# A change to a kernel

A Trainium2 kernel in Tile. Each change is traced through the code before it is run; then its result is given, and at the end why.

## The reference

~~~python
import math
import jax, jax.numpy as jnp
from jax import lax
import numpy as np
D_MODEL = 1024
BATCH = 1
SEQ = 256
DEPTH = 1
DEC_BATCH = 1
DEC_SEQ = 2048
PAST_LEN = 512
GRID_W = 64
N_HEADS = 4
HEAD_DIM = 64
V_DIM = 2 * HEAD_DIM
ATTN_WIDTH = N_HEADS * V_DIM
QK_WIDTH = N_HEADS * 2 * HEAD_DIM
N_FOUR_GROUPS = 4
FOUR_GROUP = 128
FOUR_WIDTH = N_FOUR_GROUPS * FOUR_GROUP
PROJ_WIDTH = 2 * QK_WIDTH + ATTN_WIDTH + FOUR_WIDTH
MIX_WIDTH = ATTN_WIDTH + FOUR_WIDTH
D_FF = 4 * D_MODEL
ROPE_BASE = 10000.0
ROPE_AXIS_DIM = HEAD_DIM // 2
Q_BLOCK = 128
EPS = 1e-6
kernel_name = "hybrid_diffattn_fnet_prefix_dit_step"
def rms_norm(x, g):
    xf = x.astype(jnp.float32)
    y = xf * lax.rsqrt(jnp.mean(xf * xf, axis=-1, keepdims=True) + EPS)
    return (y * g.astype(jnp.float32)).astype(x.dtype)
def adaln(cvec, w_mod, b_mod):
    m = jax.nn.silu(cvec) @ w_mod + b_mod
    return jnp.split(m[:, None, :], 6, axis=-1)
def rope_tables(n):
    rows = n // GRID_W
    row = jnp.broadcast_to(jnp.arange(rows)[:, None], (rows, GRID_W)).reshape(n).astype(jnp.float32)
    col = jnp.broadcast_to(jnp.arange(GRID_W)[None, :], (rows, GRID_W)).reshape(n).astype(jnp.float32)
    inv = ROPE_BASE ** (-jnp.arange(0, ROPE_AXIS_DIM, 2, dtype=jnp.float32) / ROPE_AXIS_DIM)
    ang_r = (row[:, None] * inv)[:, None, None, :]
    ang_c = (col[:, None] * inv)[:, None, None, :]
    return jnp.cos(ang_r), jnp.sin(ang_r), jnp.cos(ang_c), jnp.sin(ang_c)
def rotate_half_pairs(x, cos, sin):
    x1, x2 = jnp.split(x, 2, axis=-1)
    cos = cos.astype(x.dtype)
    sin = sin.astype(x.dtype)
    return jnp.concatenate([x1 * cos - x2 * sin, x2 * cos + x1 * sin], axis=-1)
def apply_axial_rope(x, tables):
    cos_r, sin_r, cos_c, sin_c = tables
    xr, xc = jnp.split(x, 2, axis=-1)
    return jnp.concatenate([rotate_half_pairs(xr, cos_r, sin_r), rotate_half_pairs(xc, cos_c, sin_c)], axis=-1)
def project(h, w_in, q_g, k_g):
    b, n, _ = h.shape
    p = h @ w_in
    q, k, v, f = jnp.split(p, [QK_WIDTH, 2 * QK_WIDTH, 2 * QK_WIDTH + ATTN_WIDTH], axis=-1)
    q = rms_norm(q.reshape(b, n, N_HEADS, 2, HEAD_DIM), q_g)
    k = rms_norm(k.reshape(b, n, N_HEADS, 2, HEAD_DIM), k_g)
    v = v.reshape(b, n, N_HEADS, V_DIM)
    f = f.reshape(b, n, N_FOUR_GROUPS, FOUR_GROUP)
    return q, k, v, f
def diff_lambda(lq1, lk1, lq2, lk2, lam_init):
    l1 = jnp.exp(jnp.sum(lq1.astype(jnp.float32) * lk1.astype(jnp.float32)))
    l2 = jnp.exp(jnp.sum(lq2.astype(jnp.float32) * lk2.astype(jnp.float32)))
    return l1 - l2 + lam_init
def diff_attention(q, k, v, lam):
    b, nq, h, _, dh = q.shape
    nblk = nq // Q_BLOCK
    scale = 1.0 / math.sqrt(dh)
    qb = q.reshape(b, nblk, Q_BLOCK, h, 2, dh).transpose(1, 0, 2, 3, 4, 5)
    def one_block(qblk):
        s = jnp.einsum('bqhmd,bkhmd->bhmqk', qblk, k).astype(jnp.float32) * scale
        p = jax.nn.softmax(s, axis=-1)
        a = p[:, :, 0] - lam * p[:, :, 1]
        return jnp.einsum('bhqk,bkhe->bqhe', a.astype(v.dtype), v)
    o = lax.map(one_block, qb)
    return o.transpose(1, 0, 2, 3, 4).reshape(b, nq, h, V_DIM)
def fourier_mix(f, w_four):
    b, n, _, _ = f.shape
    spec = jnp.fft.fft2(f.astype(jnp.float32), axes=(1, 3), norm='ortho').real.astype(f.dtype)
    return jnp.einsum('bngc,gce->bnge', spec, w_four).reshape(b, n, FOUR_WIDTH)
def merge(attn, four, subln_g, lam_init, w_out):
    b, n = attn.shape[:2]
    a = rms_norm(attn, subln_g) * (1.0 - lam_init)
    return jnp.concatenate([a.reshape(b, n, ATTN_WIDTH), four], axis=-1) @ w_out
def sq_relu_mlp(h, w1, w2):
    return jnp.square(jax.nn.relu(h @ w1)) @ w2
def setup_inputs(seed: int = 0) -> dict:
    key = jax.random.key(seed)
    ks = jax.random.split(key, 24)
    f32 = jnp.float32
    nrm = lambda k, shape, s: (jax.random.normal(k, shape, f32) * s)
    return {
        'x_prompt': nrm(ks[0], (BATCH, SEQ, D_MODEL), 1.0),
        'x_sample': nrm(ks[1], (DEC_BATCH, DEC_SEQ, D_MODEL), 1.0),
        'c': nrm(ks[2], (DEC_BATCH, D_MODEL), 1.0),
        'cache_k': nrm(ks[3], (DEC_BATCH, DEPTH, PAST_LEN, N_HEADS, 2, HEAD_DIM), 1.0),
        'cache_v': nrm(ks[4], (DEC_BATCH, DEPTH, PAST_LEN, N_HEADS, V_DIM), 1.0),
        'c_ctx': nrm(ks[5], (D_MODEL,), 1.0),
        'w_mod': nrm(ks[6], (DEPTH, D_MODEL, 6 * D_MODEL), 0.5 * D_MODEL ** -0.5),
        'b_mod': nrm(ks[7], (DEPTH, 6 * D_MODEL), 0.02),
        'norm1_g': 1.0 + nrm(ks[8], (DEPTH, D_MODEL), 0.02),
        'w_in': nrm(ks[9], (DEPTH, D_MODEL, PROJ_WIDTH), D_MODEL ** -0.5),
        'q_norm_g': 1.0 + nrm(ks[10], (DEPTH, HEAD_DIM), 0.02),
        'k_norm_g': 1.0 + nrm(ks[11], (DEPTH, HEAD_DIM), 0.02),
        'lambda_q1': nrm(ks[12], (DEPTH, HEAD_DIM), 0.1),
        'lambda_k1': nrm(ks[13], (DEPTH, HEAD_DIM), 0.1),
        'lambda_q2': nrm(ks[14], (DEPTH, HEAD_DIM), 0.1),
        'lambda_k2': nrm(ks[15], (DEPTH, HEAD_DIM), 0.1),
        'subln_g': 1.0 + nrm(ks[16], (DEPTH, V_DIM), 0.02),
        'w_four': nrm(ks[17], (DEPTH, N_FOUR_GROUPS, FOUR_GROUP, FOUR_GROUP), FOUR_GROUP ** -0.5),
        'w_out': nrm(ks[18], (DEPTH, MIX_WIDTH, D_MODEL), MIX_WIDTH ** -0.5),
        'norm2_g': 1.0 + nrm(ks[19], (DEPTH, D_MODEL), 0.02),
        'w1': nrm(ks[20], (DEPTH, D_MODEL, D_FF), D_MODEL ** -0.5),
        'w2': nrm(ks[21], (DEPTH, D_FF, D_MODEL), D_FF ** -0.5),
    }
def reference(x_prompt, x_sample, c, cache_k, cache_v, c_ctx, w_mod, b_mod, norm1_g, w_in,
              q_norm_g, k_norm_g, lambda_q1, lambda_k1, lambda_q2, lambda_k2, subln_g,
              w_four, w_out, norm2_g, w1, w2):
    xp = x_prompt
    xs = x_sample
    tables = rope_tables(xs.shape[1])
    new_k, new_v = [], []
    for l in range(DEPTH):
        lam_init = 0.8 - 0.6 * math.exp(-0.3 * l)
        lam = diff_lambda(lambda_q1[l], lambda_k1[l], lambda_q2[l], lambda_k2[l], lam_init)
        sh1, sc1, g1, sh2, sc2, g2 = adaln(c_ctx[None, :], w_mod[l], b_mod[l])
        h = rms_norm(xp, norm1_g[l]) * (1 + sc1) + sh1
        q, k, v, f = project(h, w_in[l], q_norm_g[l], k_norm_g[l])
        attn = diff_attention(q, k, v, lam)
        mix = merge(attn, fourier_mix(f, w_four[l]), subln_g[l], lam_init, w_out[l])
        xp = xp + g1 * mix
        h = rms_norm(xp, norm2_g[l]) * (1 + sc2) + sh2
        xp = xp + g2 * sq_relu_mlp(h, w1[l], w2[l])
        new_k.append(k)
        new_v.append(v)
        sh1, sc1, g1, sh2, sc2, g2 = adaln(c, w_mod[l], b_mod[l])
        h = rms_norm(xs, norm1_g[l]) * (1 + sc1) + sh1
        q, k, v, f = project(h, w_in[l], q_norm_g[l], k_norm_g[l])
        q = apply_axial_rope(q, tables)
        k = apply_axial_rope(k, tables)
        k_all = jnp.concatenate([cache_k[:, l].astype(k.dtype), k], axis=1)
        v_all = jnp.concatenate([cache_v[:, l].astype(v.dtype), v], axis=1)
        attn = diff_attention(q, k_all, v_all, lam)
        mix = merge(attn, fourier_mix(f, w_four[l]), subln_g[l], lam_init, w_out[l])
        xs = xs + g1 * mix
        h = rms_norm(xs, norm2_g[l]) * (1 + sc2) + sh2
        xs = xs + g2 * sq_relu_mlp(h, w1[l], w2[l])
    new_cache_k = jnp.stack(new_k, axis=1)
    new_cache_v = jnp.stack(new_v, axis=1)
    return (xp, xs, new_cache_k, new_cache_v)
_drawn_inputs = setup_inputs
def setup_inputs(seed=0):
    import zlib
    import numpy as np
    out = dict(_drawn_inputs(seed))
    spreads = {}
    factors = {'cache_k': 4.783,
     'cache_v': 4.024,
     'norm1_g': 3.117,
     'q_norm_g': 8.0,
     'k_norm_g': 2.759,
     'lambda_q1': 8.0,
     'lambda_k1': 3.667,
     'lambda_q2': 64.0,
     'lambda_k2': 8.0,
     'subln_g': 23.943,
     'norm2_g': 6.17}
    for name, (base, spread) in spreads.items():
        noise = np.random.default_rng([zlib.crc32(name.encode()), seed]).standard_normal(out[name].shape)
        drawn = base * np.exp(spread * noise) if base else spread * noise
        out[name] = __import__('jax').numpy.asarray(drawn.astype(out[name].dtype))
    for name, factor in factors.items():
        out[name] = (out[name] * factor).astype(out[name].dtype)
    return out
~~~

## The kernel

This version passes the check below. Parts that the changes do not touch are left out, as marked.

~~~python
import functools
import math
from contextlib import ExitStack
import numpy as np
import concourse.bass as bass
import concourse.tile as tile
from concourse import mybir
from concourse.masks import make_identity
F32 = mybir.dt.float32
F32R = mybir.dt.float32r
AF = mybir.ActivationFunctionType
ALU = mybir.AluOpType
# ... lines 13 to 15 left out
P = 128
D = 1024
KD = D // P
NP = 256
NS = 2048
NT = NP + NS
PAST = 512
H = 4
# ... lines 24 to 27 left out
TSTEP, AVS = 5.2, 6
FULL = (4, 14)
PSCALE = 512 / math.sqrt(256 * 128)
def f32(ap):
    return ap.bitcast(F32)
def body(tc, a, out):
    nc = tc.nc
    ctx = ExitStack()
    with ctx:
        const = ctx.enter_context(tc.tile_pool(name="const", bufs=1))
        dram = ctx.enter_context(tc.tile_pool(name="dram", bufs=1, space=DRAM))
        def cst(name, shape, dt=F32):
            return const.tile(shape, dt, tag=name, name=name)
        def scratch(name, shape):
            return dram.tile(shape, F32, tag=name, name=name)
        fp, fs = scratch("fp", [NP, 512]), scratch("fs", [NS // 2, 512])
        fsum, fdif, frev = (scratch(x, [NS // 2, 512]) for x in ("fsum", "fdif", "frev"))
        vs = scratch("vs", [NS, 512])
        NK = (PAST + NS, NP)
# ... lines 47 to 53 stand in the diff
        gates = [scratch(f"gate{n}", [2, D]) for n in range(2)]
        hop = [[scratch(f"hd{p}_{b}", [P, 4, 384]) for b in range(3)] for p in range(8)]
        tsum = [scratch(f"tsum{k}", [P, 3, 512]) for k in range(16)]
        sop = [[scratch(f"sd{p}_{b}", [P, 16, 384]) for b in range(3)] for p in range(8)]
        ident = cst("ident", [P, P])
        make_identity(nc, ident)
        mhalf = cst("mhalf", [P, 16])
        nc.vector.memset(mhalf, -0.5)
        ones = cst("ones", [P, 1])
        nc.vector.memset(ones, 1.0)
        modc = cst("modc", [P, 48, 2])
        scale1 = cst("scale1", [P, KD, 2])
        scale2 = cst("scale2", [P, KD, 2])
        cols = cst("cols", [P, P])
# ... lines 68 to 74 left out
        def mm3(ps, lh, ll, rh, rl, first, last):
            nc.tensor.matmul(ps, lh, rh, start=first, stop=False)
            nc.tensor.matmul(ps, lh, rl, start=False, stop=False)
            nc.tensor.matmul(ps, ll, rh, start=False, stop=last)
# ... lines 79 to 88 left out
        def setup_cond(pool, pps, rows):
            e = pool.tile([16, P], F32, tag="t2", name="e", bufs=6)
            nc.scalar.activation(e, rows[0:16, :], AF.Exp, scale=-1.0)
# ... lines 92 to 95 left out
            nc.tensor.transpose(pr, rows, ident)
            nc.vector.tensor_copy(cols, pr)
            nc.vector.tensor_scalar_mul(cols[:, 96:97], cols[:, 96:97], 1.0 - LAM_INIT)
        GN = []
        def load_gains(pool):
            shift(pool, 64, "p")
            GN.extend(pool.tile([P, P], F32, tag=f"{x}g", name=f"{x}g", bufs=1) for x in "qk")
            qg, kg = GN
            for t, n in ((qg, "q_norm_g"), (kg, "k_norm_g")):
                nc.gpsimd.dma_start(t[:, 0:64], a[n].partition_broadcast(P).rearrange("p o d -> p (o d)"))
            lq = pool.tile([P, 512], F32, tag="ff", name="lq", bufs=4)[:, 0:256].rearrange("p (n d) -> p n d", d=64)
            for i, n in enumerate(("lambda_q1", "lambda_q2", "lambda_k1", "lambda_k2")):
                nc.gpsimd.dma_start(lq[:, i, :], a[n].partition_broadcast(P).rearrange("p o d -> p (o d)"))
# ... lines 109 to 128 left out
        def mod_bias(gi, pm):
            b = cols[:, 32 + gi * 4:32 + gi * 4 + 4].unsqueeze(2).to_broadcast([P, 4, 2])
            nc.vector.tensor_add(modc[:, gi * 4:gi * 4 + 4, :], pm, b)
        def mod_group(t2, pps, gi, w):
            pr = pps.tile([P, 512], F32, tag="pg", name=f"pr{gi}")
            for k in range(KD):
                nc.tensor.matmul(pr[0:2, :], cols[:, k:k + 9:8], w[k // 2][:, k % 2, :], start=(k == 0), stop=(k == KD - 1))
            r = t2(f"mr{gi}")
            nc.scalar.copy(r[0:2, :], pr[0:2, :])
            pm = pps.tile([P, 4, 2], F32, tag="pm", name=f"pm{gi}")
            for j in range(4):
                nc.tensor.transpose(pm[:, j, :], r[0:2, j * P:(j + 1) * P], ident[0:2, 0:2])
            mod_bias(gi, pm)
        def mod_group_v(t2, sums, gi, w):
            for s in range(2):
                acc = t2(f"macc{gi}_{s}")
                for k in range(KD):
                    wk, sc = w[k // 2][:, k % 2, :], cols[:, 8 * s + k:8 * s + k + 1]
                    if k == 0:
                        nc.vector.tensor_scalar_mul(acc, wk, sc)
                    else:
                        nc.vector.scalar_tensor_tensor(acc, wk, sc, acc, op0=ALU.mult, op1=ALU.add)
                nc.vector.tensor_reduce(sums[:, gi % 4, s, :], acc.rearrange("p (c i) -> p c i", i=32), axis=AX.X, op=ALU.add,
                                        apply_transpose=True)
        FIN = {}
        def quads(t2, nm):
            z = t2(nm)[:, 0:224]
            nc.gpsimd.memset(z, 0.0)
            nc.gpsimd.tensor_add(z[:, 96:128], ident[:, 0:32], ident[:, 32:64])
            for q in (2, 3):
                nc.gpsimd.tensor_add(z[:, 96:128], z[:, 96:128], ident[:, 32 * q:32 * q + 32])
            return z
        def mod_sums(t2, pps, sums, gi):
            z = quads(t2, f"quad{gi}")
            FIN[gi] = pm = pps.tile([P, 4, 2, 4], F32, tag="pm", name=f"pm{gi}")
            for q in range(4):
                nc.tensor.matmul(pm, z[:, 96 - 32 * q:224 - 32 * q], sums[:, :, :, q::4], start=(q == 0), stop=(q == 3))
        def mod_finish(gi):
            nc.vector.tensor_add(modc[:, gi * 4:gi * 4 + 16, :].rearrange("p (g j) s -> p g j s", j=4),
                                 FIN.pop(gi).rearrange("p g s j -> p g j s"),
                                 cols[:, 32 + gi * 4:48 + gi * 4].rearrange("p (g j) -> p g j", j=4).unsqueeze(3).to_broadcast([P, 4, 4, 2]))
        def gate_store(t2, pps, n):
            c0 = (16, 40)[n]
            pr = pps.tile([P, 512], F32, tag="pg", name=f"pgate{n}")
            gr = t2(f"gr{n}")
            nc.tensor.transpose(pr[0:16, 0:P], modc[:, c0:c0 + 8, :].rearrange("p k s -> p (k s)"), ident)
            nc.scalar.copy(gr[0:16, 0:P], pr[0:16, 0:P])
            for s in range(2):
                nc.scalar.dma_start(gates[n][s].rearrange("(k p) -> k p", p=P), gr[s:16:2, 0:P])
        def gate_load(dst, n, s):
            nc.sync.dma_start(dst, gates[n][s:s + 1, :].partition_broadcast(P).rearrange("p o d -> p (o d)"))
        def mk_scale(dst, c0, gcol):
            nc.vector.tensor_scalar_add(dst, modc[:, c0:c0 + KD, :], 1.0)
            nc.vector.tensor_mul(dst, dst, cols[:, gcol:gcol + KD].unsqueeze(2).to_broadcast([P, KD, 2]))
        NRS = []
        def norm_sq(pool, xt, nm):
            junk = pool.tile([P, D], mybir.dt.bfloat16, tag="nsq", name=f"nsq{nm}", bufs=1)
            ss = pool.tile([P, 1], F32, tag="nss", name=f"nss{nm}")
            nc.scalar.activation(junk, xt, AF.Square, accum_out=ss)
            nc.vector.tensor_scalar(ss, ss, 1.0 / D, EPS, op0=ALU.mult, op1=ALU.add)
            rs = pool.tile([P, 1], F32, tag="nrs", name=f"nrs{nm}")
# ... lines 190 to 193 left out
        def norm(pool, xt, nm, dst=None):
            norm_sq(pool, xt, nm)
            norm_scale(xt, dst)
        def mod_T(pool, pps, xn, scale, shift0, s, nm, bufs=1):
            hT = pool.tile([P, KD, P], F32, tag="hT", name=f"hT{nm}", bufs=bufs)
            for b in range(2):
                pt = pps.tile([P, 4, P], F32, tag="pt", name=f"pt{nm}_{b}")
# ... lines 201 to 209 left out
        with ExitStack() as c1:
            p1 = c1.enter_context(tc.tile_pool(name="p1", bufs=2))
            wp = c1.enter_context(tc.tile_pool(name="p1w", bufs=1))
            pp = c1.enter_context(tc.tile_pool(name="p1p", bufs=2, space=PSUM))
            pps = c1.enter_context(tc.tile_pool(name="p0p", bufs=1, space=PSUM))
# ... lines 215 to 218 left out
            def t2r(nm):
                return po.tile([P, 512], F32R, tag="t2r", name=nm, bufs=6)
            X, HH, PJ, RS, QK = {}, {}, {}, {}, {}
# ... lines 222 to 239 left out
            def squares(i, m):
                if m == 0:
                    RS[i] = (p1.tile([P, 16], F32, tag="qss", name=f"qss{i}"), p1.tile([P, 16], F32, tag="qrs", name=f"qrs{i}"))
                ss, rs = RS[i]
# ... lines 244 to 293 left out
            def head_T(src, nm):
                pt = pp.tile([P, 4, P], F32, tag="pt", name=f"pt{nm}")
# ... lines 296 to 383 left out
            with tc.manual_schedule():
                with tc.tile_pool(name="p0r", bufs=3) as rows, tc.tile_pool(name="p0m", bufs=KD - 3, side="right") as more:
                    rw = load_cond(p1)
                    wm = []
                    for k in range(KD):
                        wm.append((rows if k < 3 else more).tile([P, 2048], F32, tag="row", name=f"wm{k}"))
# ... lines 390 to 395 left out
                    pt0 = [pp.tile([P, 4, P], F32, tag="pt", name=f"pta0_{b}") for b in range(2)]
# ... lines 397 to 415 left out
                W = {(g, x): [(wp if g == 2 else wr).tile([P, 512], F32R, tag=f"w{x}{g}_{k}", name=f"w{x}{g}_{k}") for k in range(KD)]
                     for g in (1, 0, 3, 2) for x in "hl"}
                wh, wl = ([W[g, x] for g in range(4)] for x in "hl")
                with tc.tile_pool(name="p0h", bufs=6, reuse_waits="tile") as halves:
                    wraw = []
                    def w_half(n):
                        k, h = divmod(n, 2)
                        wraw.append(halves.tile([P, 1024], F32, tag="half", name=f"win{k}_{h}"))
# ... lines 424 to 436 left out
                    pm = pps.tile([P, 10, 2], F32, tag="pg", name="pm10")
                    pq = pps.tile([P, 2, 6], F32, tag="pm", name="pm6")
# ... lines 439 to 496 left out
                            pt1[b] = pp.tile([P, 4, P], F32, tag="pt", name=f"pta1_{b}")
# ... lines 498 to 501 left out
                po = c1.enter_context(tc.tile_pool(name="p1o", bufs=2, reuse_waits="tile"))
# ... lines 503 to 550 left out
            V = nc.vector
# ... lines 552 to 633 left out
        with ExitStack() as c2:
# ... lines 635 to 638 left out
            pp = c2.enter_context(tc.tile_pool(name="f_p", bufs=2, space=PSUM, reuse_waits="tile"))
            ys = [yp.tile([P, NS], F32, tag=f"ys{g}", name=f"ys{g}") for g in range(4)]
            cw = []
            def yT(dst, g, A, B, w, mirror_dst, parity=False):
# ... lines 643 to 653 left out
                def go():
# ... lines 655 to 660 left out
                    V = nc.gpsimd if g == 3 else nc.vector
# ... lines 662 to 723 left out
            REV = {}
            def reverse(n, t):
                d, T = DD[n], n // P // 2
# ... lines 727 to 730 left out
            def even_odd(n, t):
                if (n, t) not in REV:
                    reverse(n, t)
                d, T, ps = DD[n], n // P // 2, REV.pop((n, t))
# ... lines 735 to 762 left out
            with tc.manual_schedule():
# ... lines 764 to 783 left out
                A = [None] * 4
# ... lines 785 to 798 left out
                for g in range(4):
# ... lines 800 to 802 left out
                    B = evac(pa, 1, 512, f"o{g}_1")
# ... lines 804 to 835 left out
        WOUT, LASTO, MIX0 = [], [], []
        c3o = ExitStack()
        with ExitStack() as c3_:
            aks = [kv_even.enter_context(tc.tile_pool(name="a_ke", bufs=1, side="right", reuse_waits="tile")),
                   c3_.enter_context(tc.tile_pool(name="a_ko", bufs=1, side="right", reuse_waits="tile"))]
# ... lines 841 to 848 left out
            def PRO():
                return pPO.tile([P, 512], F32, tag="po", name="po")
            class Head:
                def __init__(self, s, h):
# ... lines 853 to 856 left out
                    self.tok0 = (NP, 0)[s] // P
                    self.hc = slice(h * P, h * P + P)
                def load_k(self):
                    ak = self.ak = kp if self.s else aks[self.h % 2]
                    self.KS = []
                    for m in range(2):
                        t = ak.tile([P, self.nk], F32R, tag=f"KS{m}_{self.s}", name=f"KS{m}{self.nm}")
                        nc.sync.dma_start(f32(t), kd[self.s][self.h, m])
                        self.KS.append(t)
                def load_v(self):
                    s, h, ak = self.s, self.h, self.ak
                    self.V = ak.tile([P, self.nkt, 2, P], F32R, tag=f"V_{s}", name=f"V{self.nm}")
                    nc.sync.dma_start(f32(self.V), vd[s][h])
                    self.vf = {}
                    if not s:
                        for kb in FULL:
                            t = ak.tile([P, 2, P], F32, tag=f"vf{kb}", name=f"vf{kb}{self.nm}")
                            r = (kb - 4) * P
                            nc.sync.dma_start(t, vs[r:r + 2 * P, self.hc].rearrange("(t p) e -> p t e", p=P))
# ... lines 876 to 878 left out
            class Group:
                def __init__(self, hd, g):
                    self.hd, self.g, self.nm = hd, g, f"{hd.nm}_{g}"
                    self.S, self.mx, self.sm, self.p0, self.p1, self.tot = {}, {}, {}, {}, {}, {}
                    self.pt, self.A = {}, {}
                    self.po, self.half = None, []
                    self.nmul = 0
                    self.edge = 20 * g - 1 if hd.h == hd.s == 0 and g < 2 else None
                    self.last = hd.h == H - 1 and g == NS // 256 - 1
                    self.drain = hd.h == H - 1 and g == NS // 256 - 2
                def qload(self):
                    self.Q = at.tile([P, 2, 2, 256], F32R, tag="Q", name=f"Q{self.nm}", bufs=3)
                    nc.sync.dma_start(f32(self.Q), qd[self.hd.s][self.hd.h, self.g])
                    if self.nm == "s0_0":
                        shift(at, 128, "a")
                    self.op = aks[0] if self.last else at
                    self.s0e = self.op.tile([P, 2], F32, tag="s0e", name=f"s0e{self.nm}", bufs=1 if self.last else 6)
                def bank(self, nm, tag):
                    if self.edge is not None:
                        self.edge += 1
                        n = self.edge % (7 if self.last or self.drain else 8)
                        if n == 7:
                            return PRO()
                        tag = "pt" if n > 4 else "S"
                    if self.g == 1 and self.edge == 32:
                        self.edge = None
                    return (pS if tag == "S" else pT).tile([P, 512], F32, tag=tag, name=nm)
                def fill(self, j, m, b):
# ... lines 907 to 911 left out
                    w = min(512, self.hd.nk - b * 512)
                    S = self.bank(f"S{self.nm}_{j}_{m}_{b}", "S")
                    for x in range(2):
                        nc.tensor.matmul(S[:, :w], self.Q[:, x, m, j * P:j * P + P], self.hd.KS[m][:, b * 512:b * 512 + w],
# ... lines 916 to 919 left out
                def comb(self, j, m):
                    nc.vector.tensor_reduce(self.mx[j][:, m, 6:7], self.mx[j][:, m, 0:self.hd.nbk], axis=AX.X, op=ALU.max, negate=True)
                def exp(self, j, m, b):
                    nk, nm = self.hd.nk, f"{self.nm}_{j}"
# ... lines 924 to 930 left out
                    else:
                        x = int(c0 >= PCUT)
                        if (j, x) not in self.p1:
                            self.p1[j, x] = at.tile([P, min(nk, (PCUT, 2560 - PCUT)[x])], F32, tag=f"P1{x}_{self.hd.s}", name=f"P1{nm}_{x}")
                        dst = self.p1[j, x][:, c0 - x * PCUT:c0 - x * PCUT + w]
                    nc.scalar.activation(dst, S, AF.Exp, bias=self.mx[j][:, m, 6:7], accum_out=self.sm[j][:, m, b:b + 1])
                def combine(self, j):
                    nk, tot = self.hd.nk, self.tot[j]
                    nc.vector.tensor_reduce(tot[:, 0:2], self.sm[j][:, :, 0:self.hd.nbk], axis=AX.X, op=ALU.add)
                    nc.vector.reciprocal(tot[:, 2:3], tot[:, 1:2])
                    nc.gpsimd.tensor_scalar(tot[:, 3:4], tot[:, 0:1], tot[:, 2:3], nlam, op0=ALU.mult, op1=ALU.mult)
                    nc.gpsimd.tensor_scalar(self.s0e[:, j:j + 1], tot[:, 0:1], tot[:, 0:1], EPS, op0=ALU.mult, op1=ALU.mult)
                    for x in range(2):
                        lo, hi = (512 if j and self.last else 0, PCUT)[x], min(nk, (PCUT, 2560)[x])
# ... lines 945 to 948 left out
                        nc.gpsimd.tensor_scalar(p, p, tot[:, 3:4], 0.0, op0=ALU.mult, op1=ALU.add)
                        nc.gpsimd.tensor_add(d, d, p)
                def combine_v(self, j):
                    d = self.p0[j][:, 0:512]
                    nc.vector.scalar_tensor_tensor(d, self.p1[j, 0][:, 0:512], self.tot[j][:, 3:4], d, op0=ALU.mult, op1=ALU.add)
                def tr(self, kb):
                    if not kb:
                        self.edge = -1 if self.last else None
                    if self.drain and kb == 10:
                        self.edge = -1
                    pt = self.bank(f"pt{self.nm}_{kb}", "pt")
                    for t in range(2):
                        for j in range(2):
                            c = (t * 2 + j) * P
                            nc.tensor.transpose(pt[:, c:c + P], self.p0[j][:, (kb + t) * P:(kb + t + 1) * P], ident)
                    self.pt[kb] = pt
                def ah(self, kb):
                    full = kb in self.hd.vf
                    t = at.tile([P, 512], F32 if full else F32R, tag="af" if full else "ah", name=f"ah{self.nm}_{kb}", bufs=2 if full else 4)
                    (nc.vector.tensor_copy if self.drain and kb == FULL[0] else nc.scalar.copy)(t, self.pt[kb])
                    self.A[kb] = [t]
                def al(self, kb):
                    t = at.tile([P, 512], F32R, tag="al", name=f"al{self.nm}_{kb}", bufs=4)
                    nc.vector.tensor_sub(t, self.pt[kb], f32(self.A[kb][0]))
                    self.A[kb].append(t)
                def mul(self, kb):
                    if self.po is None:
                        self.po = PRO()
                    A = self.A.pop(kb)
                    for t in range(2):
                        c = slice(t * 256, t * 256 + 256)
                        first = self.nmul == 0
                        self.nmul += 1
                        last = self.nmul == self.hd.nkt
                        if len(A) == 1:
                            x = P if kb in self.half and not t else 0
                            nc.tensor.matmul(self.po[:, x:256], self.hd.vf[kb][:, t, :], A[0][:, t * 256 + x:t * 256 + 256], start=first, stop=last)
                        else:
                            mm3(self.po[:, 0:256], self.hd.V[:, kb + t, 0, :], self.hd.V[:, kb + t, 1, :], A[0][:, c], A[1][:, c], first, last)
                def mul_part(self, kb):
                    self.half.append(kb)
                    nc.tensor.matmul(self.po[:, 0:P], self.hd.vf[kb][:, 0, :], self.A[kb][0][:, 0:P], start=False, stop=False)
# ... lines 991 to 1015 stand in the diff
                    self.tl = [at.tile([P, 10], F32, tag="tlp", name=f"tl{self.nm}_{j}") for j in range(2)]
                def scores(self, j, m):
                    for x in range(2):
                        nc.tensor.matmul(PRO()[:, 256:512], self.Q[:, x, m, j * P:j * P + P], self.hd.KS[m],
                                         start=False, stop=(x == 1), skip_group_check=True)
                def rowmax(self, j, m):
                    nc.vector.tensor_reduce(self.tl[j][:, m:m + 1], PRO()[:, 256:512], axis=AX.X, op=ALU.max, negate=True)
                def exp(self, j, m):
                    d = at.tile([P, 256], F32, tag=f"P{m}_1", name=f"P{m}{self.nm}_{j}", bufs=2 - m)
                    (self.p1 if m else self.p0)[j] = d
                    nc.scalar.activation(d, PRO()[:, 256:512], AF.Exp, bias=self.tl[j][:, m:m + 1], accum_out=self.tl[j][:, 2 + m:3 + m])
                def combine(self, j):
                    t, p = self.tl[j], self.p1[j]
                    nc.vector.reciprocal(t[:, 4:5], t[:, 3:4])
                    nc.gpsimd.tensor_scalar(t[:, 5:6], t[:, 2:3], t[:, 4:5], nlam, op0=ALU.mult, op1=ALU.mult)
                    nc.gpsimd.tensor_scalar(self.s0e[:, j:j + 1], t[:, 2:3], t[:, 2:3], EPS, op0=ALU.mult, op1=ALU.mult)
                    nc.gpsimd.tensor_scalar(p, p, t[:, 5:6], 0.0, op0=ALU.mult, op1=ALU.add)
                    nc.gpsimd.tensor_add(self.p0[j], self.p0[j], p)
                def ah(self):
                    t = at.tile([P, 512], F32R, tag="ahp", name=f"ah{self.nm}", bufs=1)
                    nc.scalar.copy(t, self.pt[0])
                    self.A[0] = [t]
                def al(self):
# ... lines 1039 to 1055 stand in the diff
            T = TSTEP
            u = T / 5.0
            def load_wout():
                ak = aks[0]
                wv = a["w_out"][0].rearrange("(k p) n -> p k n", p=P)
                ts = [ak.tile([P, NK[0]], F32R, tag=f"KS{m}_0", name=f"wout{m}") for m in range(2)]
                ts.append(ak.tile([P, NK[0] // P, 2, P], F32R, tag="V_0", name="wout2").rearrange("p t x e -> p (t x e)"))
                for n, k in ((0, 0), (0, 1), (1, 2), (1, 3), (2, 4), (2, 5), (2, 6), (2, 7)):
# ... lines 1064 to 1079 stand in the diff
                add(base - 18 * T + 0.7 if h else -3.04 * T, hd.load_k)
                add(base - 14 * T + 0.7 if h else 0.9 * T, hd.load_v)
                add(base + 2 * T + 0.7, hp.load_k)
                add(base + 2 * T + 0.71, hp.load_v)
                gp = Prompt(hp, 0)
                G = [base + (AVS + 4 * g) * T for g in range(8)]
                add(G[1] - 3 * T, gp.qload)
                for j in range(2):
                    for m in range(2):
# ... lines 1089 to 1097 stand in the diff
                    for st in range(4):
                        j, m = divmod(st, 2)
                        t0 = base + st * T
                        for b in range(hd.nbk):
                            add(t0 - T + (0.76 + 0.66 * b) * u, gr.fill, j, m, b)
                            add(t0 - T + (1.26 + 0.66 * b) * u, gr.rowmax, j, m, b)
                            add(t0 + 0.66 * b * u, gr.exp, j, m, b)
                        add(t0 - 0.45 * u, gr.comb, j, m)
                        if m:
                            add(t0 + (4.5 if gr.last and j else 5.9) * u, gr.combine, j)
                            if gr.last and j:
                                add(t0 + T + 5.3 * u, gr.combine_v, j)
                    kbs = list(range(0, hd.nkt, 2))
                    for q in range(4):
                        w = base + (AVS + q) * T
                        if q % 2 == 0:
                            order = [kbs.pop(0) for _ in range(2)]
                            tr_t, ah_t, al_t = [0.7, 2.2], [3.3, 3.8], [4.6, 5.2]
                        else:
                            order = [kbs.pop(0) for _ in range(3)]
                            tr_t, ah_t, al_t = [0.7, 2.2, 3.86], [3.3, 3.8, 4.4], [None, 4.6, 5.2]
                        for n, kb in enumerate(order):
                            add(w + tr_t[n] * u, gr.tr, kb)
                            add(w + (2.0 if gr.drain and kb == FULL[0] else ah_t[n]) * u, gr.ah, kb)
                            if al_t[n]:
                                add(w + al_t[n] * u, gr.al, kb)
                            add(w + T + (3.9 + 0.01 * n) * u, gr.mul, kb)
# ... lines 1125 to 1140 stand in the diff
        ORDER = (1, 6, 2, 7, 5, 4, 3)
        NF = DFF // P // 2
        w1s = a["w1"][0].rearrange("(k p) f -> p k f", p=P)
        RAW, HR = {}, {}
        def bf(q):
            b, f = divmod(q, NF)
            return b, (NF - 1 - f if b % 2 else f)
        def raw(nm, src):
            t = ms1.tile([P, 512], F32, tag="raw", name=nm, bufs=8)
            nc.sync.dma_start(t.rearrange("p (k f) -> p k f", f=src.shape[-1]) if len(src.shape) == 3 else t, src)
# ... lines 1151 to 1168 left out
        def op(nm, shared=True):
# ... lines 1170 to 1172 left out
        def t_load(n):
            p, k = PO[n // 16], n % 16
            TR[n] = []
            for rc in {1: (11,), 2: (21,), 3: (22,), 5: (0,), 7: (1,), 6: (2,), 4: (2, 21)}[p]:
                r, c = divmod(rc, 10)
                src = w2s[:, r - 1, k, (c - 1) * 512:c * 512] if r else tsum[k][:, c]
                TR[n].append(raw(f"b{rc}_{n}", src))
        def t_prep(n):
# ... lines 1181 to 1183 left out
            hi, lo = op(f"T{n}", n % (16 + AHEAD) < OPB)
            nc.scalar.copy(hi, src)
# ... lines 1186 to 1191 left out
        def s_prep(m):
# ... lines 1193 to 1195 left out
            nc.scalar.copy(hi, src)
# ... lines 1197 to 1204 left out
        ITEMS.append((NQ - 1, 3))
# ... lines 1206 to 1209 left out
        def w_cast(n):
            if n < len(ITEMS):
                q, p = wset(ITEMS[n][0]), ITEMS[n][1]
                if (q, p) not in WO5:
                    WO5[q, p] = op(f"W{q}_{p}")
                    nc.scalar.copy(WO5[q, p][0], RAW[q][LEFT[p]])
                    LO.append((q, p))
# ... lines 1217 to 1221 left out
        def h_halves(b, p, x):
            HR[b, p] = []
            for n in range(2):
                t = ms2s.tile([P, 2, 384], F32R, tag=f"s{x}", name=f"hs{b}_{p}_{n}", bufs=2)
                nc.sync.dma_start(f32(t), hop[p][b][:, 2 * n:2 * n + 2, :])
                HR[b, p].append((slice(2 * n, 2 * n + 2), f32(t)))
# ... lines 1228 to 1230 left out
        def h_parts(b, p):
# ... lines 1232 to 1238 left out
            src = src if isinstance(src, list) else [(slice(0, 4), src)]
            def high():
                for c, t in src:
                    nc.scalar.copy(hi[:, c, :], t)
# ... lines 1243 to 1273 left out
        NTH = NT // P // 2
# ... lines 1275 to 1277 left out
        with c3o, ExitStack() as c4, ExitStack() as c4x, ExitStack() as c4w:
            tm = c4.enter_context(tc.tile_pool(name="o_m", bufs=2, reuse_waits="tile"))
            wl1 = c4.enter_context(tc.tile_pool(name="o_wl", bufs=1, reuse_waits="tile"))
            t4 = c4.enter_context(tc.tile_pool(name="o_t", bufs=2, reuse_waits="tile"))
            shift(t4, 128, "o")
            wh1 = c4.enter_context(tc.tile_pool(name="o_wh", bufs=1, reuse_waits="tile"))
            tg = c4.enter_context(tc.tile_pool(name="o_g", bufs=2, reuse_waits="tile"))
            tx = c4x.enter_context(tc.tile_pool(name="o_x", bufs=2, reuse_waits="tile"))
            wp0 = c4w.enter_context(tc.tile_pool(name="o_w0", bufs=1, reuse_waits="tile"))
            pp = c4.enter_context(tc.tile_pool(name="o_p", bufs=2, space=PSUM, reuse_waits="tile"))
            g1 = [tg.tile([P, D], F32, tag=f"g1_{s}", name=f"g1_{s}", bufs=1) for s in range(2)]
            WO = [[[q.tile([P, 512], F32R, tag=f"wo{x}{hf}_{k}", name=f"wo{x}{hf}_{k}") for k in range(KD)] for x, q in zip("hl", qs)]
                  for hf, qs in ((0, (wp0, wp0)), (1, (wh1, wl1)))]
            M, XT, XN, HT, PS = {}, {}, {}, {}, {}
            def w_split(hf, k0=0, k1=KD):
# ... lines 1293 to 1300 stand in the diff
                    XT[i] = [f32(ms2s.tile([P, 2, 384], F32R, tag="sh", name=f"xo{i}_{hf}", bufs=2)).rearrange("p a b -> p (a b)")[:, 0:512]
                             for hf in range(2)]
                    for hf in range(2):
                        nc.sync.dma_start(XT[i][hf], src[:, hf * 512:hf * 512 + 512])
                else:
# ... lines 1306 to 1325 stand in the diff
                nc.vector.tensor_sub(ml, mT, f32(mh))
                M[i] = [[t[:, k, :] for k in range(KD)] for t in (mh, ml)]
            def x_half(i, hf):
                return XT[i][hf] if i == LAST else XT[i][:, hf * 512:hf * 512 + 512]
            def out_mm(i, hf, k0=0, k1=KD):
                mh, ml = M[i]
                if not k0:
                    PS[i, hf] = pp.tile([P, 512], F32, tag="po", name=f"po4_{i}_{hf}", bufs=3)
                po = PS[i, hf]
                wh, wl = WO[hf]
                for k in range(k0, k1):
                    mm3(po, mh[k], ml[k], wh[k], wl[k], k == 0, k == KD - 1)
# ... lines 1338 to 1348 left out
            def x_norm(i):
                XN[i] = tg.tile([P, D], F32, tag="xn", name=f"xn{i}")
                norm(t4, XT[i], f"b{i}", XN[i])
            def finish(i):
# ... lines 1353 to 1355 left out
                b, c = t // 3, slice(t % 3 * P, t % 3 * P + P)
# ... lines 1357 to 1363 left out
                T = [t4.tile([P, 4, P], F32, tag="ht", name=f"ht{n}_{t}", bufs=6) for n in range(4)]
                nc.gpsimd.tensor_sub(T[0], b12, b11)
                nc.gpsimd.tensor_sub(T[1], b22, T[0])
                nc.gpsimd.tensor_sub(T[2], b22, b12)
                nc.gpsimd.tensor_sub(T[3], T[1], b21)
                for p, src in ((1, b11), (6, T[1]), (2, b21), (7, T[2]), (5, T[0]), (4, T[3]), (3, b22)):
                    nc.sync.dma_start(hop[p][b][:, :, c], src)
            with tc.manual_schedule():
                N4 = len(seq)
                s0, s1, s2 = seq[:3]
                mix_load(s1)
                x_load(s0)
# ... lines 1376 to 1379 left out
                mix(s0)
                w_split(1, 1, 4)
                out_mm(s0, 1, 0, 2)
                for fn in LASTO[:2]:
                    fn()
                w_split(1, 4)
                out_mm(s0, 1, 2, 4)
                for fn in LASTO[2:]:
                    fn()
                mix(s1)
                out_mm(s0, 1, 4)
# ... lines 1391 to 1397 left out
                out_post(s0, 1)
                out_mm(s0, 0)
                out_post(s1, 1)
                mix(s2)
                out_post(s0, 0)
                x_store(s0)
                x_norm(s0)
# ... lines 1405 to 1410 left out
                finish(s0)
                for n, i in enumerate(seq[2:], 2):
# ... lines 1413 to 1444 left out
        with c5r, ExitStack() as c5:
            hp.update((p, c5.enter_context(tc.tile_pool(name=f"m_h{p}", bufs=1, reuse_waits="tile"))) for p in (3, 4, 5, 7, 2))
            shift(hp[3], 64, "h")
            t5 = c5.enter_context(tc.tile_pool(name="m_t", bufs=2, reuse_waits="tile"))
            pp = c5.enter_context(tc.tile_pool(name="m_p", bufs=2, space=PSUM, reuse_waits="tile"))
            PSB, U, G = {}, {}, {}
# ... lines 1451 to 1467 left out
            def mms(q, p):
                b = q // NF
                bank = {1: "A", 2: "A", 6: "B", 7: "B", 5: "C", 3: "C", 4: "D"}[p]
                first = p in (1, 6, 5, 4)
                if first:
                    PSB[q, bank] = pp.tile([P, 384], F32, tag=f"p{bank}", name=f"p{bank}{q}")
# ... lines 1474 to 1524 left out
            FIN = {}
            def flat(nm):
                return ms1.tile([P, 4, 384], F32, tag="hr", name=nm, bufs=3).rearrange("p a b -> p (a b)")
            def fin_norm():
                rs = fss[:, 3:4]
# ... lines 1530 to 1538 left out
            def fin_T(n):
# ... lines 1540 to 1542 left out
                bank, k0, k1 = (("C", 0, 3), ("D", 3, 6), ("D", 6, 8))[n]
                pt = pp.tile([P, 384], F32, tag=f"p{bank}", name=f"ptf{n}")
# ... lines 1545 to 1554 left out
            def fin_sums(n):
                b11, b21, b12, b22 = FIN["a"][:, 0], FIN["a"][:, 1], FIN["h"][:, 0:4, :], FIN["h"][:, 4:8, :]
                if n == 0:
                    T = FIN["T"] = flat("tf").rearrange("p (n k t) -> p n k t", n=3, t=P)
                    nc.vector.tensor_sub(T[:, 0], b12, b11)
                    nc.vector.tensor_sub(T[:, 1], b22, T[:, 0])
                else:
                    T = FIN["T"]
# ... lines 1563 to 1568 left out
            FINISH = {10: (fin_norm, ()), 12: (fin_scale, ()), 13: (fin_T, (0,)), 14: (fin_T, (1,)), 15: (fin_T, (2,)),
# ... lines 1570 to 1572 left out
            with tc.manual_schedule():
                for n, (q, p) in enumerate(ITEMS):
                    b, last = q // NF, q % NF == NF - 1 and q // NF < 2
# ... lines 1576 to 1596 left out
                    fn, args = FINISH.get(n, (None, ()))
# ... lines 1598 to 1660 left out
        with ExitStack() as c6:
            wk = own["wk"] = c6.enter_context(tc.tile_pool(name="y_w", bufs=2, reuse_waits="tile"))
            t6 = own["t6"] = c6.enter_context(tc.tile_pool(name="y_t", bufs=2, reuse_waits="tile"))
            pp = c6.enter_context(tc.tile_pool(name="y_p", bufs=2, space=PSUM, reuse_waits="tile"))
# ... lines 1665 to 1763 left out
    return dict(att=att, four=four, xnew=xnew)
# ... lines 1765 to 1815 left out
~~~

## The check

Each version is built for the chip and then run in the instruction-level simulator with its race detector on. The run must end, and the outputs must be finite and agree with the reference within bounds. A version can fail by a data race, a semaphore race, a deadlock, NaN or inf, wrong values, a read of memory that it has not written, or a refusal by the build. The simulator fills memory that was never written with NaN and refuses most reads of bytes that still belong to an earlier tile. Tile gives a tile its slot at its first write; tiles of one tag take their slots in the order in which the code first writes them, while other ready work may be reordered; a deadlock over slots is found when the kernel is built. The race detector takes semaphore waits and drains, with what follows from them, as order. Queue order serves between TensorE's matmuls and transposes, except in the row-tile case below; on another engine it does not order a compute instruction's write after an earlier compute instruction's read, whatever the distance. It also counts as data races, when nothing orders them, two engines on one PSUM bank and 32-partition quadrant, reads included; two matmuls from different row tiles of one tiling mode into one bank and quadrant; and two Pool instructions in which different Q7 cores both read or both write the same 16 partitions, the cores being counted from each operand's start partition. A wait on an engine's compute instruction covers its earlier compute instructions. Most reads of SBUF or PSUM bytes last written under another tensor's name are refused, padding included.

## Change 1, to the kernel above

~~~diff
--- before.py
+++ after.py
@@ -47,7 +47,8 @@
         kd = [scratch(f"kd{s}", [H, 2, P, NK[s]]) for s in range(2)]
         vd = [scratch(f"vd{s}", [H, P, NK[s] // P, 2, P]) for s in range(2)]
         qd = [scratch(f"qd{s}", [H, (NS, NP)[s] // 256, P, 2, 2, 256]) for s in range(2)]
-        att = [scratch(f"att{i}", [P, 512]) for i in range(NT // P)]
+        att = [scratch(f"att{i}", [512, 2 * P]) for i in range(NT // 256)]
+        rsd = [scratch(f"rs{h}", [NT // 256, 256]) for h in range(H)]
         four = scratch("four", [512, NT])
         xnew = [scratch(f"xnew{i}", [P, D]) for i in range(NT // P)]
         HB = NT // 2
@@ -991,25 +992,29 @@
                 def o1(self):
                     self.oT = self.op.tile([P, 256], F32, tag="oT", name=f"oT{self.nm}", bufs=1 if self.last else 2)
                     nc.scalar.copy(self.oT, self.po[:, 0:256])
+                def oq(self):
+                    self.osq = self.op.tile([P, 256], F32, tag="rb", name=f"osq{self.nm}", bufs=2)
+                    nc.scalar.activation(self.osq, self.oT, AF.Square)
                 def o2(self):
                     for j in range(2):
-                        nc.tensor.transpose(self.po[:, 256 + j * P:256 + j * P + P], self.oT[:, j * P:j * P + P], ident)
-                def o3(self):
-                    self.o = self.op.tile([P, 256], F32, tag="o", name=f"o{self.nm}")
-                    nc.vector.tensor_copy(self.o, self.po[:, 256:512])
-                def o4(self):
-                    osq = self.op.tile([P, P], F32, tag="osq", name=f"osq{self.nm}", bufs=1)
+                        nc.tensor.matmul(PRO()[:, 256 + j:257 + j], self.osq[:, j * P:j * P + P], ones, start=True, stop=True)
+                def o5(self):
                     self.oss = self.op.tile([P, 4], F32, tag="oss", name=f"oss{self.nm}")
-                    for j in range(2):
-                        nc.scalar.activation(osq, self.o[:, j * P:j * P + P], AF.Square, accum_out=self.oss[:, j:j + 1])
-                def o5(self):
-                    nc.vector.scalar_tensor_tensor(self.oss[:, 0:2], self.oss[:, 0:2], 1.0 / P, self.s0e, op0=ALU.mult, op1=ALU.add)
+                    nc.vector.scalar_tensor_tensor(self.oss[:, 0:2], PRO()[:, 256:258], 1.0 / P, self.s0e, op0=ALU.mult, op1=ALU.add)
                     pow_mhalf(self.oss[:, 2:4], self.oss[:, 0:2], 2)
+                def place(self):
+                    return nc.gpsimd if self.last else nc.sync, self.hd.tok0 // 2 + self.g
                 def o6(self):
-                    for j in range(2):
-                        c = slice(j * P, j * P + P)
-                        nc.gpsimd.tensor_scalar(self.o[:, c], self.o[:, c], self.oss[:, 2 + j:3 + j], 0.0, op0=ALU.mult, op1=ALU.add)
-                        (nc.gpsimd if self.last else nc.sync).dma_start(att[self.hd.tok0 + self.g * 2 + j][:, self.hd.hc], self.o[:, c])
+                    q, n = self.place()
+                    q.dma_start(rsd[self.hd.h][n].rearrange("(j p) -> p j", p=P), self.oss[:, 2:4])
+                def o7(self):
+                    q, n = self.place()
+                    self.rb = self.op.tile([P, 256], F32, tag="rb", name=f"rb{self.nm}", bufs=2)
+                    q.dma_start(self.rb, rsd[self.hd.h][n:n + 1].partition_broadcast(P).rearrange("p o d -> p (o d)"))
+                def o8(self):
+                    q, n = self.place()
+                    nc.gpsimd.tensor_mul(self.oT, self.oT, self.rb)
+                    q.dma_start(att[n][self.hd.hc], self.oT)
             class Prompt(Group):
                 def qload(self):
                     super().qload()
@@ -1039,17 +1044,15 @@
                     t = at.tile([P, 512], F32R, tag="alp", name=f"al{self.nm}", bufs=1)
                     nc.vector.tensor_sub(t, self.pt[0], f32(self.A[0][0]))
                     self.A[0].append(t)
-                def mul(self, j):
+                def mul(self):
                     (ah, al), V = self.A[0], self.hd.V
-                    n = 0
                     for t in range(2):
-                        c = slice((t * 2 + j) * P, (t * 2 + j) * P + P)
-                        for l, r in ((ah[:, c], V[:, t, 0, :]), (ah[:, c], V[:, t, 1, :]), (al[:, c], V[:, t, 0, :])):
-                            n += 1
-                            nc.tensor.matmul(PRO()[:, 256 + j * P:256 + j * P + P], l, r, start=False, stop=(n == 6), skip_group_check=True)
-                def o3(self):
-                    self.o = self.op.tile([P, 256], F32, tag="o", name=f"o{self.nm}")
-                    nc.vector.tensor_copy(self.o, PRO()[:, 256:512])
+                        c = slice(t * 256, t * 256 + 256)
+                        for n, (l, r) in enumerate(((0, ah), (1, ah), (0, al))):
+                            nc.tensor.matmul(PRO()[:, 256:512], V[:, t, l, :], r[:, c], start=False, stop=(t == 1 and n == 2), skip_group_check=True)
+                def o1(self):
+                    self.oT = self.op.tile([P, 256], F32, tag="oT", name=f"oT{self.nm}", bufs=2)
+                    nc.scalar.copy(self.oT, PRO()[:, 256:512])
             ev = []
             def add(t, fn, *args):
                 ev.append((t, len(ev), fn, args))
@@ -1064,16 +1067,10 @@
                     w = f32(ts[n])[:, k % 2 * D:k % 2 * D + D] if n < 2 else f32(ts[n])[:, (k - 4) * D:(k - 3) * D]
                     nc.sync.dma_start(w, wv[:, k, :])
                     WOUT.append(w)
-                MIX0.extend((f32(ts[0])[:, 2 * D:2 * D + 512], f32(ts[2])[:, 4 * D:5 * D].rearrange("p (k t) -> p k t", t=P)))
-                nc.sync.dma_start(MIX0[1][:, 4:8, :], four[:, 0:P].rearrange("(k p) t -> p k t", p=P))
+                MIX0.append(f32(ts[2])[:, 4 * D:5 * D].rearrange("p (k t) -> p k t", t=P))
+                nc.sync.dma_start(MIX0[0][:, 4:8, :], four[:, 0:P].rearrange("(k p) t -> p k t", p=P))
             def mix0_load():
-                nc.sync.dma_start(MIX0[0], att[0])
-            def mix0_tr(gr):
-                MIX0.append(gr.bank("pmx0", "pt"))
-                for k in range(4):
-                    nc.tensor.transpose(MIX0[2][:, k * P:k * P + P], MIX0[0][:, k * P:k * P + P], ident)
-            def mix0_copy():
-                nc.scalar.activation(MIX0[1][:, 0:4, :].rearrange("p k t -> p (k t)"), MIX0[2], AF.Copy, scale=cols[:, 96:97])
+                nc.sync.dma_start(MIX0[0][:, 0:4, :], att[0][:, 0:P].rearrange("(k p) t -> p k t", p=P))
             for h in range(H):
                 hd, hp = Head(0, h), Head(1, h)
                 base = h * 32 * T
@@ -1089,9 +1086,9 @@
                         for t, fn in ((0.4, gp.scores), (0.85, gp.rowmax), (2.7, gp.exp)):
                             add(G[1 + 2 * j + m] + t * u, fn, j, m)
                     add(G[2 + 2 * j] + 8 * u, gp.combine, j)
-                for t, fn, *args in ((0.25, gp.tr, 0), (0.9, gp.ah), (1.4, gp.al), (15.4, gp.mul, 0), (17.0, gp.mul, 1),
-                                     (20.85, gp.o3), (39.5, gp.o4), (40.2, gp.o5), (40.6, gp.o6)):
-                    add(G[5] + (t - 5 if h == H - 1 and t > 30 else t) * u, fn, *args)
+                for t, fn, *args in ((0.25, gp.tr, 0), (0.9, gp.ah), (1.4, gp.al), (17.0, gp.mul), (20.85, gp.o1), (21.3, gp.oq),
+                                     (28.6, gp.o2), (29.9, gp.o5), (33.0, gp.o6), (44.0, gp.o7), (49.0, gp.o8)):
+                    add(G[5] + t * u, fn, *args)
                 for g in range(hd.ng):
                     gr = Group(hd, g)
                     add(base - (4 if h or g > 1 else 3) * T + 0.6 * u if base else -3.03 * T, gr.qload)
@@ -1125,16 +1122,14 @@
                             if q == 3 and not n:
                                 add(w + 3.95 * u, gr.mul_part, kb)
                     w = base + (AVS + 5) * T + 1.0 * u
-                    for t, fn in ((0, gr.o1), (0.4, gr.o2), (0.75 if gr.last else 4.25, gr.o3), (8.5, gr.o4), (9.2, gr.o5), (9.6, gr.o6)):
+                    for t, fn in ((0, gr.o1), (0.4, gr.oq), (2.3, gr.o2), (3.3, gr.o5), (6.0, gr.o6), (9.0, gr.o7), (13.6, gr.o8)):
                         if gr.last and t:
                             LASTO.append(fn)
                         else:
                             add(w + t * u, fn)
                     base += 4 * T
             add(base - 16 * T, load_wout)
-            add(base + T + 0.7 * u, mix0_load)
-            add(base + (AVS - 1) * T + 2.5 * u, mix0_tr, gr)
-            add(base + (AVS - 1) * T + 4.45 * u, mix0_copy)
+            add(base + (AVS - 2) * T + 0.7 * u, mix0_load)
             with tc.manual_schedule():
                 for _, _, fn, args in sorted(ev, key=lambda e: (e[0], e[1])):
                     fn(*args)
@@ -1293,8 +1288,12 @@
                 c = slice(hf * 512, hf * 512 + 512)
                 wh, wl = WO[hf]
                 for k in range(k0, k1):
-                    nc.scalar.copy(wh[k], WOUT[k][:, c])
-                    nc.vector.tensor_sub(wl[k], WOUT[k][:, c], f32(wh[k]))
+                    if k < H:
+                        nc.scalar.activation(wh[k], WOUT[k][:, c], AF.Copy, scale=cols[:, 96:97])
+                        nc.vector.scalar_tensor_tensor(wl[k], WOUT[k][:, c], cols[:, 96:97], f32(wh[k]), op0=ALU.mult, op1=ALU.subtract)
+                    else:
+                        nc.scalar.copy(wh[k], WOUT[k][:, c])
+                        nc.vector.tensor_sub(wl[k], WOUT[k][:, c], f32(wh[k]))
             def x_load(i):
                 src = a["x_prompt"][0][i * P:i * P + P] if i < 2 else a["x_sample"][0][i * P - NP:i * P - NP + P]
                 if i == LAST:
@@ -1306,20 +1305,12 @@
                     XT[i] = tx.tile([P, D], F32, tag="x", name=f"xo{i}", bufs=3)
                     nc.sync.dma_start(XT[i], src)
             def mix_load(i):
-                am = tx.tile([P, 512], F32, tag="am", name=f"am{i}")
-                nc.sync.dma_start(am, att[i])
-                mT = tx.tile([P, 8, P], F32, tag="mT", name=f"mT{i}")
+                M[i] = mT = tx.tile([P, 8, P], F32, tag="mT", name=f"mT{i}")
+                c = i % 2 * P
+                nc.sync.dma_start(mT[:, 0:4, :], att[i // 2][:, c:c + P].rearrange("(k p) t -> p k t", p=P))
                 nc.sync.dma_start(mT[:, 4:8, :], four[:, i * P:i * P + P].rearrange("(k p) t -> p k t", p=P))
-                M[i] = am, mT
             def mix(i):
-                if i == s0:
-                    mT = MIX0[1]
-                else:
-                    am, mT = M[i]
-                    pm = PRO().rearrange("p (k t) -> p k t", t=P)
-                    for k in range(4):
-                        nc.tensor.transpose(pm[:, k, :], am[:, k * P:k * P + P], ident)
-                    nc.scalar.activation(mT[:, 0:4, :], pm, AF.Copy, scale=cols[:, 96:97])
+                mT = MIX0[0] if i == s0 else M[i]
                 mh = tm.tile([P, KD, P], F32R, tag="mh", name=f"mh{i}")
                 ml = tm.tile([P, KD, P], F32R, tag="ml", name=f"ml{i}")
                 nc.vector.tensor_copy(mh, mT)
~~~

### Trace

**Step 1. Hunks in order.**
- Scratch: `att` becomes nine DRAM tiles of [512, 256], with rows as head×feature and columns as tokens. New `rsd[h]` is [9, 256].
- `Group`: `o3` and `o4` go. `oq` squares `oT` into tag `rb` (bufs=2). `o2` writes one-column sums to `PRO()[:, 256+j:257+j]` with `start=True`. `o5` reads PSUM columns 256:258. `o6` stores to `rsd`, `o7` broadcasts it into `rb`, and `o8` multiplies and stores to `att`.
- `Prompt`: `mul` produces the transposed output in 256:512, and `o1` copies it.
- `MIX0`: loses its row-major part, and `mix0_tr` and `mix0_copy` vanish.
- Event times for the prompt change, as do those for each group.
- `w_split` folds the sub-norm gain into rows k<4. `mix_load` and `mix` read the transposed `att`.

**Step 2. Layout of att and rsd.**
For s=0, `tok0` is 2, so n = 1+g and runs 1..8. For s=1, n = 0. Both index nine tiles correctly. `att[n][self.hd.hc]` takes rows h·128..h·128+127, shape [128, 256], which matches `oT`. `mix_load(i)` reads `att[i // 2]`, columns `i % 2 * P`; i=5 gives tile 2, columns 128:256, which is group 1, second half. The `(k p) t -> p k t` view puts head k at mT[:, k]. `rsd[h][n]` is written as `(j p) -> p j` from [P, 2] and read back as 256 values on every partition, so token j·128+p meets column j·128+p. The index algebra holds.

**Step 3. Prompt mul.**
The transposed probability tile has c = (t·2+j)·P, so `ah[:, t*256:t*256+256]` holds both query halves for key tile t. With lhsT V [keys, 128] the result is [e, 256]. The products are Vhi·ah, Vlo·ah and Vhi·al, for t=0 and 1, six in all. The stop flag falls at t=1, n=2. This is correct provided the written bits of 256:512 are clear at the first one.

**Step 4. The gain fold.**
`wh[k] = round(w·g)`, and `wl[k] = w·g − wh` through mult then subtract. `cols[:, 96:97]` is per feature within a head, and row k·128+p of w_out has feature p for k<4. The fold is exact to the split, and the operands are SBUF fp32. The gain on activations disappears from `mix` and `mix0_copy` together, so it is not applied twice.

**Step 5. What is PRO()?**
The definition returns `pPO.tile([P, 512], F32, tag="po", name="po")`; the lines for the pool are left out. In the printed passing code `scores` writes `PRO()[:, 256:512]` and `rowmax` reads `PRO()[:, 256:512]` from another call, so the calls must name one and the same bank. Every owner of columns 256:512 therefore shares physical bytes, and only the event order keeps them apart.

**Step 6. Event times of the bank.**
T = 5.2 and u = 1.04, so T = 5u. Take B as the head's starting base. G[g] = B + (6+4g)T and a group period is 20u.
For group g, the first `mul` is at G[g] + T + 3.9u = G[g]+8.9u, with start on columns 0:256. The last muls fall at about G[g]+23.9u. `o1` is at w = B+4gT+11T+u = G[g]+26u, `oq` at 26.4u, `o2` at 28.3u and `o5` at 29.3u. The next group's first mul is at 28.9u. That start clears the bank's bits but not its data, as the Trainium skill's PSUM page says, so the sums survive until `o5`.
First trip, g=0: the sums are written at G[0]+28.3u and read at 29.3u. Prompt `scores` at G[2]+0.4u is G[0]+40.4u, far away. Bits set by `o2` are cleared at 28.9u, before `scores`. That is clean.

**Step 7. Prompt uses of columns 256:512.**
`scores` at G[1..4]+0.4u and `exp` at +2.7u come before the group `o2` at G+8.3u. Prompt `mul` at G[5]+17u follows group 5's start at G[5]+8.9u, which followed group 4's `o2` at G[5]+8.3u, so bits are clear and the first product overwrites. Prompt `o1` at 20.85u reads before group 5's `o2` at 28.3u. No trouble there.

**Step 8. Prompt o2 against group 5.**
`Prompt` inherits `o2`: its printed methods are `qload`, `scores`, `rowmax`, `exp`, `combine`, `ah`, `al`, `mul` and `o1`. So it too writes `PRO()[:, 256 + j:257 + j]`. Its event is `(28.6, gp.o2)` from G[5], followed by `(29.9, gp.o5)`. Does this fall inside group 5's window? In units of u from G[5]:
- 28.3: group 5 `o2` writes 256:258.
- 28.6: prompt `o2` writes 256:258 with start=True.
- 28.9: group 6 first `mul`, columns 0:256.
- 29.3: group 5 `o5` reads 256:258.
- 29.9: prompt `o5` reads 256:258.

In terms of T: G[5] = B+26T; group 5 w = B+31T+u, so `o2` is B+31T+3.3u and `o5` is B+31T+4.3u. Prompt `o2` is B+26T+28.6u = B+31T+3.6u. The list is sorted by time and issued in that order, so the program itself says that the prompt's sums overwrite group 5's before group 5 reads them. Tile orders the accesses as written, so no race arises; the value is simply wrong.

**Step 9. Size of the error.**
Group 5's `oss` becomes (prompt sum of squares)/128 + its own `s0e`. The sample output mixes in `cache_v`, scaled by 4.024, has its own softmax sum as common factor, and has different lambda-weighted rows. The unnormalised `oT` of the sample and of the prompt have unrelated row norms, so the rms factor is wrong for 256 sample tokens, in all four heads (`for h in range(H)` adds the same offsets each time). These tokens' attention part is misscaled by a token-dependent factor, with `subln_g` scaled by 23.9, which reaches `xs`. Values stay finite: both terms are positive.

**Step 10. Slots of rb and oT.**
In `rb`, from G[5]: group 4's `rb` runs 15–19.6, prompt `osq` 21.3–28.6, group 5 `osq` 26.4–28.3, group 5 `rb` 29+6=35 to 39.6, prompt `rb` 44–49, group 6 `osq` 46.4–48.3. At most two are live. `oT`: prompt 20.85–49, group 5 26–39.6, group 6 from 46; two are live, and the free slot is group 5's. No cycle is seen with allocation from the free pool.

**Step 11. Remaining places.**
`LASTO` now holds oq, o2, o5, o6, o7, o8; `[:2]` runs oq and o2, the rest follow before `mix(s1)`. `mix0_load` is at G[7]+10.7u, after the last head's prompt `o8` at G[7]+9u, so `att[0]` is complete. In `o2`, `osq` and `ones` are fp32 SBUF. In `o5` there is one PSUM input. `oss` lives 29.3–32 and 29.9–33, within two buffers. The pool total of `aks[0]` cannot be formed from the printed lines.

**Step 12. Weighing.**
The collision in step 8 is certain on every schedule, as it is in the written order. No printed line leads to a build refusal, race or deadlock. The forecast is finite but wrong sample outputs, from group 5 normalised with the prompt's sums of squares.

Verdict before the run: it gives wrong values (chance of passing: 5 in 100).

### Result

The version gave wrong values.

~~~text
output 0 (1, 256, 1024): relative error 5.343e-06 (under 2e-2 is asked for); farthest at (0, 33, 582): -34.96038055419922 for -34.96240997314453
output 1 (1, 2048, 1024): relative error 5.529e-02 (under 2e-2 is asked for); farthest at (0, 1405, 693): 24.535526275634766 for 58.106910705566406
output 2 (1, 1, 256, 4, 2, 64): relative error 5.525e-07 (under 2e-2 is asked for); farthest at (0, 0, 3, 0, 0, 33): 1.4231475591659546 for 1.4231384992599487
output 3 (1, 1, 256, 4, 128): relative error 5.867e-07 (under 2e-2 is asked for); farthest at (0, 0, 59, 0, 54): -10.116050720214844 for -10.116064071655273
~~~

## Trying a fix

Step 8 found it: prompt `o2` lands between group 5's `o2` and `o5`. Only output 1 fails, at 5.529e-02; its farthest token, 1405, lies in group 5 (1280 to 1535). The prompt's write and read must both precede group 5's sums, outside any open accumulation.

~~~diff
--- before.py
+++ after.py
@@ -1088,5 +1088,5 @@
                     add(G[2 + 2 * j] + 8 * u, gp.combine, j)
                 for t, fn, *args in ((0.25, gp.tr, 0), (0.9, gp.ah), (1.4, gp.al), (17.0, gp.mul), (20.85, gp.o1), (21.3, gp.oq),
-                                     (28.6, gp.o2), (29.9, gp.o5), (33.0, gp.o6), (44.0, gp.o7), (49.0, gp.o8)):
+                                     (24.5, gp.o2), (25.5, gp.o5), (33.0, gp.o6), (44.0, gp.o7), (49.0, gp.o8)):
                     add(G[5] + t * u, fn, *args)
                 for g in range(hd.ng):
~~~

Group 5's last `mul` is at 23.92u, so the `start=True` at 24.5u clears bits of a finished group and leaves the data for `o1` at 26u. Prompt `o5` reads at 25.5u, before group 5's `o2` at 28.3u. The prompt's `oss` lives longer, to 33u, beside only group 5's, which fits two buffers if that is the pool's count. A second hidden error in output 1 is the remaining, small risk. Chance of passing: 93 in 100.

The patched version passed the check.

The run confirms that the shared-column overwrite was the fault; the patched version was not run on a chip. The patch cures it: prompt `o5` now reads before group 5 writes. "must both precede group 5's sums" is too narrow, since prompt columns 258:260 at the old times would also keep the sums apart. The change is kept whole. The columns stay shared, so safety rests on event times, and the prompt's `oss` is held longer.

## Why change 1 failed

Event order decides: a value left in shared PSUM columns must be read before the program writes those columns again, because Tile keeps the written order, right or wrong. The columns are shared because `Prompt` inherits `o2` and `o5`, and every `PRO()` names one bank. Before the change, `o4` accumulated each group's squares into that group's own SBUF `oss` tile. The wrong order was the program's own, so a chip would compute the same wrong values (not run).

The trace in hindsight. The forecast before the first run was right. Step 8 decided it, by seeing that `Prompt` inherits `o2` and by setting both users' events in one list; the recount from `(28.6, gp.o2)`, `(2.3, gr.o2)` and `(3.3, gr.o5)` agrees. The result supports step 9's prediction of finite errors in the sample output, and its farthest token fits group 5. The patched version, which changes only two event times of the prompt, gives no sign in the simulator against steps 2, 3, 4, 7 and 11; step 10's slots held too, with the prompt's `osq` now released earlier. Step 5 inferred the single bank from printed uses because the pool lines are left out, and step 11 left the space total of `aks[0]` open; the build ran.

To carry over. When a change moves a per-group result into fixed columns of a shared PSUM bank, list by event time every write and read of those columns, those of inherited methods included, and check that no write for another result falls between a result's first write and its last read.
